# A change to a kernel

A Trainium2 kernel in raw Bass. Each change is traced through the code before it is run; then its result is given, and at the end why.

## The inputs

From the reference program:

~~~python
D_MODEL = 2048
BATCH = 1
SEQ = 256
DEPTH = 2
N_MIXERS = 3
EPS = 1e-6
SB_HEADS = 16
SB_HEAD_DIM = D_MODEL // SB_HEADS
SB_BLOCK = 128
GM_WIDTH = D_MODEL
GM_GROUPS = 16
GM_GROUP_DIM = GM_WIDTH // GM_GROUPS
GM_CHUNK = 128
RET_HEADS = 8
RET_QK_DIM = D_MODEL // RET_HEADS
RET_V_DIM = 2 * D_MODEL // RET_HEADS
RET_CHUNK = 128
ROPE_BASE = 10000.0
D_FF = -(-8 * D_MODEL // (3 * 256)) * 256
kernel_name = "hybrid_sb_gmlp_retention_trunk"
_drawn_inputs = setup_inputs
def setup_inputs(seed: int = 0) -> dict:
    key = jax.random.key(seed)
    ks = jax.random.split(key, 20)
    D, f32 = D_MODEL, jnp.float32
    n_sb = len(range(0, DEPTH, N_MIXERS))
    n_gm = len(range(1, DEPTH, N_MIXERS))
    n_ret = len(range(2, DEPTH, N_MIXERS))
    def w(k, shape, fan_in):
        return jax.random.normal(k, shape, f32) * (fan_in ** -0.5)
    def gain(k, shape):
        return 1.0 + 0.02 * jax.random.normal(k, shape, f32)
    return {
        "x": jax.random.normal(ks[0], (BATCH, SEQ, D), f32),
        "sb_norm": gain(ks[1], (n_sb, D)),
        "sb_w_qkv": w(ks[2], (n_sb, D, 3 * D), D),
        "sb_w_o": w(ks[3], (n_sb, D, D), D),
        "gm_norm": gain(ks[4], (n_gm, D)),
        "gm_w_in": w(ks[5], (n_gm, D, 2 * GM_WIDTH), D),
        "gm_v_norm": gain(ks[6], (n_gm, GM_WIDTH)),
        "gm_w_s": w(ks[7], (n_gm, GM_GROUPS, GM_CHUNK, GM_CHUNK), GM_CHUNK),
        "gm_b_s": 1.0 + 0.1 * jax.random.normal(ks[8], (n_gm, GM_GROUPS, GM_CHUNK), f32),
        "gm_w_o": w(ks[9], (n_gm, GM_WIDTH, D), GM_WIDTH),
        "ret_norm": gain(ks[10], (n_ret, D)),
        "ret_w_qkvg": w(ks[11], (n_ret, D, 6 * D), D),
        "ret_gn": gain(ks[12], (n_ret, 2 * D)),
        "ret_w_o": w(ks[13], (n_ret, 2 * D, D), 2 * D),
        "ffn_norm": gain(ks[14], (DEPTH, D)),
        "ffn_w_gate_up": w(ks[15], (DEPTH, D, 2 * D_FF), D),
        "ffn_w_down": w(ks[16], (DEPTH, D_FF, D), D_FF),
        "final_norm": gain(ks[17], (D,)),
    }
def setup_inputs(seed=0):
    import zlib
    import numpy as np
    out = dict(_drawn_inputs(seed))
    spreads = {}
    factors = {'sb_norm': 3.363,
     'gm_norm': 4.231,
     'gm_v_norm': 24.365,
     'ffn_norm': 3.083,
     'final_norm': 7.972,
     'gm_b_s': 2.741}
    for name, (base, spread) in spreads.items():
        noise = np.random.default_rng([zlib.crc32(name.encode()), seed]).standard_normal(out[name].shape)
        drawn = base * np.exp(spread * noise) if base else spread * noise
        out[name] = __import__('jax').numpy.asarray(drawn.astype(out[name].dtype))
    for name, factor in factors.items():
        out[name] = (out[name] * factor).astype(out[name].dtype)
    return out
~~~

## The kernel

This version passes the check below. Parts that the changes do not touch are left out, as marked.

~~~python
import concourse.bass as bass
from concourse import mybir
from contextlib import ExitStack
def hybrid_trunk(nc, x, sb_norm, sb_w_qkv, sb_w_o, gm_norm, gm_w_in, gm_v_norm, gm_w_s, gm_b_s, gm_w_o,
                 ffn_norm, ffn_w_gate_up, ffn_w_down, final_norm, out):
    f32 = mybir.dt.float32
    f32r = mybir.dt.float32r
    bf16 = mybir.dt.bfloat16
    ALU = mybir.AluOpType
    ACT = mybir.ActivationFunctionType
    AX = mybir.AxisListType
    P = 128
    Q = 32
    S, D = x.shape
    RT = S // P
    F = ffn_w_down.shape[1]
    CH = 512
    KD = D // P
    KF = F // P
# ... lines 20 to 25 stand in the diff
    SB_SCALE = float(DH) ** -0.5
    RING = 4
    LEAD = 3
    KP = 2
    PD = KD // KP
    PF = KF // KP
    assert PD % RING == 0 and 2 * PF % RING == 0
    AT_QKV = 0
    AT_SBO = AT_QKV + 3 * ND * PD
    AT_UP = [AT_SBO + ND * PD, 0]
    AT_DOWN = [AT_UP[0] + 2 * NF * PD, 0]
# ... lines 37 to 39 left out
    AT_DOWN[1] = AT_UP[1] + 2 * NF * PD
# ... lines 41 to 46 left out
    with ctx:
        def sb(name, shape, dt=f32):
            return ctx.enter_context(nc.sbuf_tensor(name, shape, dt))
        def sem(name):
            return ctx.enter_context(nc.semaphore(name))
# ... lines 52 to 55 left out
        w_hi = sb("w_hi", [P, RING, KP, CH], f32r)
        w_lo = sb("w_lo", [P, RING, KP, CH], f32r)
        gate = sb("gate", [P, RT, CH])
        res = sb("res", [P, RT, CH])
        gain_bc = sb("gain_bc", [P, D])
# ... lines 61 to 66 left out
        junk = sb("junk", [P, RT, CH], bf16)
        sumsq = sb("sumsq", [P, 5, RT, ND])
        total = sb("total", [P, 6, RT])
        rstd = sb("rstd", [P, 6, RT])
# ... lines 71 to 77 left out
        assert (R0 - nc.lookup_mloc(w_hi).addr) % CH == 0
        HB = KF * S * 4
        def at(name, offset, shape, dt=f32):
            return nc.alloc_sbuf_tensor_at(name, shape, dt, offset=R0 + offset)
        hid_hi = at("hid_hi", 0, [P, KF, S], f32r)
        hid_lo = at("hid_lo", HB, [P, KF, S], f32r)
        rows_first = at("rows_first", 0, [KD, P])
        FREE = KD * S * 4
# ... lines 86 to 104 stand in the diff
        vn = at("vn", HB + FREE, [P, RT, D])
        wsT = at("wsT", HB + FREE + RT * D * 4, [P, KD, P])
        ws_raw = at("ws_raw", FREE, [P, KD, P])
        u_s = at("u_s", FREE + KD * P * 4, [P, RT, CH])
        ws_cur = at("ws_cur", FREE + KD * P * 4 + CB, [P, TC, P])
        acc = ctx.enter_context(nc.psum_tensor("acc", [P, 2 * RT * CH], f32))
        tp = [ctx.enter_context(nc.psum_tensor(f"tp{i}", [P, TC * S], f32)) for i in range(2)]
        raw_loaded = [sem(f"raw_loaded{i}") for i in range(RING)]
        hi_ready, lo_ready, used = sem("hi_ready"), sem("lo_ready"), sem("used")
        consts_filled, consts_ready = sem("consts_filled"), sem("consts_ready")
        first_loaded, rows_loaded = sem("first_loaded"), sem("rows_loaded")
        rows_turned, cols_ready = sem("rows_turned"), sem("cols_ready")
        x_loaded = [sem(f"x_loaded{c}") for c in range(ND)]
        x0_rest_loaded, w0_half_loaded = sem("x0_rest_loaded"), sem("w0_half_loaded")
        half_hi, half_lo, warm_filled = sem("half_hi"), sem("half_lo"), sem("warm_filled")
        n_turned = [sem(f"n{m}_turned") for m in range(4)]
        n_hi = [sem(f"n{m}_hi") for m in range(4)]
        n_lo = [sem(f"n{m}_lo") for m in range(4)]
# ... lines 123 to 133 stand in the diff
        f_res = [sem(f"f_res{i}") for i in range(2)]
        f_turned = [sem(f"f_turned{i}") for i in range(2)]
        f_hi = [sem(f"f_hi{i}") for i in range(2)]
        f_lo = [sem(f"f_lo{i}") for i in range(2)]
        vgain_loaded, fgain_loaded, ws_loaded = sem("vgain_loaded"), sem("fgain_loaded"), sem("ws_loaded")
        ws_turned, wsT_ready, gelu_ready, stats_ready = (sem("ws_turned"), sem("wsT_ready"), sem("gelu_ready"),
                                                         sem("stats_ready"))
        vn_step, vn_ready, ws_cur_ready, mixed_ready = (sem("vn_step"), sem("vn_ready"), sem("ws_cur_ready"),
# ... lines 142 to 149 stand in the diff
            return base // RING + it * (per // RING) + p // RING + 1
        def acc_at(chunk, rt):
            return acc[:, bass.ds(half(chunk) * (RT * CH) + rt * CH, CH)]
        def acc_both(chunk):
# ... lines 154 to 157 left out
        def _(sp):
            def load_x(cs, done):
                sp.dma_start(h[:, :, cs], x[:, cs].rearrange("(r p) n -> p r n", p=P)).then_inc(done, 16)
            def load(base, it, per, p, src, k0):
                if not (base == 0 and isinstance(it, int) and it == 0 and p < RING):
                    sp.wait_ge(lo_ready, base + it * per + p - RING + 1)
                sp.dma_start(raw[:, p % RING], src[:, k0:k0 + KP, :]).then_inc(raw_loaded[p % RING], 16)
            qkv = sb_w_qkv[0].rearrange("(k p) n -> p k n", p=P)
            def qkv_body(j, first):
                for sec in range(3):
                    src = qkv[:, :, bass.ds(j * CH + sec * D, CH)]
                    for p in range(PD):
                        if first and sec == 0 and p == 0:
                            sp.dma_start(raw[:, 0, 0:KP // 2], src[:, 0:KP // 2, :]).then_inc(w0_half_loaded, 16)
                            load_x(slice(0, CH // 2), x_loaded[0])
                            sp.dma_start(raw[:, 0, KP // 2:KP], src[:, KP // 2:KP, :]).then_inc(raw_loaded[0], 16)
# ... lines 174 to 178 left out
            def square(base, w, first=0):
                src = w.rearrange("(k p) n -> p k n", p=P)
# ... lines 181 to 183 left out
            def ffn(layer):
                up = ffn_w_gate_up[layer].rearrange("(k p) n -> p k n", p=P)
                with sp.Fori(0, NF) as i:
                    for sec in range(2):
                        src = up[:, :, bass.ds(i * CH + sec * F, CH)]
# ... lines 189 to 191 left out
                with sp.Fori(0, ND // 2) as i:
                    for cc in range(2):
                        src = down[:, :, bass.ds(i * (2 * CH) + cc * CH, CH)]
# ... lines 195 to 205 left out
            for sec in range(2):
                with sp.Fori(0, ND) as c:
                    for p in range(PD):
                        load(AT_GMI + sec * ND * PD, c, PD, p, w_in[:, :, bass.ds(c * CH + (1 - sec) * D, CH)], p * KP)
# ... lines 210 to 220 stand in the diff
                         (minus_half[:, :], -0.5), (left[:, ZW:ZW + 2], 1.0)):
                nc.gpsimd.memset(t, v).then_inc(consts_filled, 1)
            pool.wait_ge(consts_filled, 6)
            def select(t, op, fill, base, pattern, mul):
# ... lines 225 to 231 left out
            for m, src in enumerate((ffn_norm[0], gm_norm[0], ffn_norm[1])):
                nc.gpsimd.dma_start(rows[m * KD:(m + 1) * KD, :],
                                    src.rearrange("(k p) -> k p", p=P)).then_inc(rows_loaded, 16)
            nc.gpsimd.dma_start(rows[3 * KD:4 * KD, :], gm_b_s[0]).then_inc(rows_loaded, 16)
            def power(m):
                pool.wait_ge(n_total[m], 1)
                nc.gpsimd.tensor_tensor(out=rstd[:, m, :], in0=total[:, m, :], in1=minus_half[:, :],
                                        op=ALU.pow).then_inc(n_rstd[m], 1)
            power(0)
            nc.gpsimd.dma_start(gain_bc[:, :], gm_v_norm[0:1, :].to_broadcast([P, D])).then_inc(vgain_loaded, 16)
            power(1)
            pool.wait_ge(used, AT_GMI)
# ... lines 244 to 254 left out
        def _(act):
# ... lines 256 to 264 left out
            def turned_gained(m, c, seen):
                act.wait_ge(n_turned[m], seen)
                for k in range(TC):
                    last = nc.scalar.activation(tile(xT_hi, c * TC + k),
                                                tp[0 if m or half(c) == 0 else 1][:, k * S:(k + 1) * S], ACT.Copy,
                                                scale=cols[:, bass.ds(c * TC + (m * KD + k), 1)])
                last.then_inc(n_hi[m], 1)
            def x_tiles_gained(ks, seen):
                act.wait_ge(n_turned[0], seen)
                for k in ks:
                    nc.scalar.activation(tile(xT_hi, k), tp[half(k // TC)][:, (k % TC) * S:(k % TC + 1) * S], ACT.Copy,
                                         scale=cols[:, k:k + 1]).then_inc(n_hi[0], 1)
            def split_half(p, n, done):
                ks = slice(n * KP // 2, (n + 1) * KP // 2)
                nc.scalar.activation(w_hi[:, p, ks], raw[:, p, ks], ACT.Copy).then_inc(done, 1)
            def squares(m, c, src):
                for r in range(RT):
                    last = nc.scalar.activation(junk[:, r], src[:, r], ACT.Square,
                                                accum_out=sumsq[:, m, r, bass.ds(c, 1)])
                last.then_inc(n_sq[m], 1)
            def carry(which, m, c):
                act.wait_ge(res_ready[which], c + 1)
                nc.scalar.activation(h[:, :, bass.ds(c * CH, CH)], res[:, :, :], ACT.Copy)
                squares(m, c, res)
# ... lines 289 to 291 left out
            def q_or_k(j, sec, dst, done, t_end):
                act.wait_ge(used, AT_QKV + j * (3 * PD) + t_end)
                if not isinstance(j, int):
                    act.wait_ge(qk_turned, j * 2 - 1 + sec)
# ... lines 296 to 334 stand in the diff
            nc.scalar.activation(cols[:, 0:KD], tp[1][:, 0:KD], ACT.Copy).then_inc(cols_ready, 1)
            act.wait_ge(cols_ready, 1)
            x_tiles_gained((0, 1), 1)
            act.wait_ge(raw_loaded[0], 16)
# ... lines 339 to 346 left out
            def qkv_round(j, with_attention):
                for t in range(3 * PD):
# ... lines 349 to 351 left out
                    if not with_attention:
                        if 3 <= t < 3 + ND:
                            c = t - 3
                            if c:
                                act.wait_ge(n_sq[0], c)
                            squares(0, c, h[:, :, c * CH:(c + 1) * CH])
                        if t == 6:
                            act.wait_ge(rows_turned, 2)
                            nc.scalar.activation(cols[:, KD:5 * KD], tp[0][:, 0:4 * KD],
                                                 ACT.Copy).then_inc(cols_ready, 1)
                    if t == PD - 1:
                        if not with_attention:
                            act.wait_ge(n_rstd[0], 1)
                        q_or_k(j, 0, q_s, q_out, PD)
# ... lines 366 to 372 stand in the diff
            with act.Fori(1, ND) as j:
                qkv_round(j, True)
            g = ND - 1
# ... lines 376 to 391 stand in the diff
                with act.Fori(first, ND) as c:
                    for p in range(PD):
                        ahead(base, c, PD, p)
                        if p == 1:
# ... lines 396 to 399 left out
            def gate_silu(layer, i):
                act.wait_ge(used, AT_UP[layer] + PD + i * (2 * PD))
                for r in range(RT):
                    last = nc.scalar.activation(gate[:, r], acc_at(0, r), ACT.Silu,
                                                scale=rstd[:, 1 + 2 * layer, r:r + 1])
                last.then_inc(gate_ready[layer], 1)
            def hidden_high(layer, i):
                act.wait_ge(f_turned[layer], i + 1)
                nc.scalar.activation(hid_hi[:, bass.ds(i * TC, TC), :],
                                     tp[1][:, :].rearrange("p (k t) -> p k t", k=TC), ACT.Copy).then_inc(f_hi[layer], 1)
# ... lines 410 to 461 left out
            def y_high(c):
                act.wait_ge(y_turned, c + 1)
                nc.scalar.activation(hid_hi[:, bass.ds(c * TC, TC), :],
                                     tp[0][:, :].rearrange("p (k t) -> p k t", k=TC), ACT.Copy).then_inc(y_hi, 1)
# ... lines 466 to 474 left out
                u_chunk(c, True)
            for p in range(PD):
                ahead(AT_GMO, 0, PD, p)
                if p == 1:
# ... lines 479 to 492 stand in the diff
                    if t == PD and it == 0:
# ... lines 494 to 507 stand in the diff
                dve.wait_ge(hi_ready, base + it * per + p + 1)
                nc.vector.tensor_tensor(w_lo[:, p % RING], raw[:, p % RING], w_hi[:, p % RING].bitcast(f32),
                                        ALU.subtract).then_inc(lo_ready, 1)
            def ahead(base, it, per, p):
                if not (base == AT_DOWN[1] and isinstance(it, int) and base + it * per + p + LEAD >= PIECES):
# ... lines 513 to 521 left out
            def x_tiles_low(ks):
                for k in ks:
                    dve.wait_ge(n_hi[0], k // 2 * 2 + 2)
                    nc.vector.scalar_tensor_tensor(
                        out=tile(xT_lo, k), in0=tp[half(k // TC)][:, (k % TC) * S:(k % TC + 1) * S],
                        scalar=cols[:, k:k + 1], in1=tile(xT_hi, k).bitcast(f32), op0=ALU.mult,
                        op1=ALU.subtract).then_inc(n_lo[0], 1)
            def split_half(p, n, ready, seen, done):
                ks = slice(n * KP // 2, (n + 1) * KP // 2)
                dve.wait_ge(ready, seen)
                nc.vector.tensor_tensor(w_lo[:, p, ks], raw[:, p, ks], w_hi[:, p, ks].bitcast(f32),
                                        ALU.subtract).then_inc(done, 1)
            def turn_res(p, ready, seen, done):
# ... lines 535 to 543 left out
                if p == 5:
                    last.then_inc(done, 1)
            def mean_square(m, seen):
                dve.wait_ge(n_sq[m], seen)
                nc.vector.tensor_reduce(out=total[:, m, :], in_=sumsq[:, m], op=ALU.add, axis=AX.X).then_inc(n_step[m], 1)
                dve.wait_ge(n_step[m], 1)
                nc.vector.tensor_scalar(total[:, m, :], total[:, m, :], 1.0 / D, EPS, ALU.mult,
                                        ALU.add).then_inc(n_total[m], 1)
            def add_residual(which, chunk, seen, dst):
# ... lines 553 to 570 stand in the diff
                units = ((0, 1), (2,), (3,), (4,), (5,), (6,), (7,))[(t - 1) % PD]
                if t % PD == 1:
                    dve.wait_ge(ready, j + 1)
                for n in units:
                    for b in (2 * (n % 2), 2 * (n % 2) + 1):
                        a = n // 2
                        last = nc.vector.transpose(
                            dst[b * Q:(b + 1) * Q, :, :].rearrange("p k (r q t) -> p k r q t", r=RT, q=4)[:, :, :, a],
# ... lines 579 to 588 stand in the diff
                nc.vector.tensor_tensor_scan(left[:, ZW - 1::-1], keep[:, ZW - 1::-1], stop[:, ZW - 1::-1], 1.0,
                                             ALU.mult, ALU.max).then_inc(scan_ready, 1)
                dve.wait_ge(scan_ready, n)
                nc.vector.tensor_tensor(prob[:, :], take[:, :], left[:, 1:ZW + 1], ALU.mult).then_inc(prod_ready, 1)
                dve.wait_ge(prod_ready, n)
                for b in (0, 2):
                    last = nc.vector.tensor_tensor(prob[:, b * P:(b + 1) * P], prob[:, b * P:(b + 1) * P], below[:, :],
                                                   ALU.mult)
                last.then_inc(prob_ready, 1)
            def o_low(g, i):
                dve.wait_ge(o_hi, g * HG + (i + 1))
# ... lines 600 to 617 stand in the diff
            x_tiles_low((0, 1))
            split_half(0, 1, hi_ready, 1, lo_ready)
            x_tiles_low((2, 3))
            split_half(1, 0, half_hi, 2, half_lo)
            split_half(1, 1, hi_ready, 2, lo_ready)
# ... lines 623 to 626 left out
            def qkv_round(j, with_attention):
                for t in range(3 * PD):
                    if t in (1, 2) and not with_attention:
                        x_tiles_low(range((t + 1) * TC, (t + 2) * TC))
                    ahead(AT_QKV, j, 3 * PD, t)
                    if t == 6 and not with_attention:
                        mean_square(0, ND)
                    if with_attention:
# ... lines 635 to 661 stand in the diff
                    gained_low(1, 0, 1)
                    dve.wait_ge(n_sq[1], 1)
                    add_residual(0, 1, AT_SBO + 2 * PD, res[:, :, :])
            def residual_rest(which, m, base, first):
                with dve.Fori(first, ND) as c:
                    for p in range(PD):
                        ahead(base, c, PD, p)
                        turn_res(p, res_ready[which], c, n_turned[m])
                        if p == 7:
                            gained_low(m, c - 1, c)
                        if p == PD - 1:
                            dve.wait_ge(n_sq[m], c)
                            add_residual(which, c, base + PD + c * PD, res[:, :, :])
            residual_rest(0, 1, AT_SBO, 2)
            def up_out(layer, i):
                dve.wait_ge(used, AT_UP[layer] + 2 * PD + i * (2 * PD))
# ... lines 678 to 763 left out
            def gated(c):
                dve.wait_ge(mixed_ready, c + 1)
                dve.wait_ge(gelu_ready, c + (ND + 1))
                for r in range(RT):
                    for g in range(TC):
                        cs = slice(g * P, (g + 1) * P)
# ... lines 770 to 806 left out
            for p in range(PD):
                ahead(AT_GMO, 0, PD, p)
                if p == 1:
                    y_low(ND - 1)
                if p == PD - 1:
                    add_residual(2, 0, AT_GMO + PD, res[:, :, :])
# ... lines 813 to 818 stand in the diff
                    last = nc.vector.tensor_tensor(h[:, r, c * CH:(c + 1) * CH], h[:, r, c * CH:(c + 1) * CH],
                                                   gain_bc[:, c * CH:(c + 1) * CH], ALU.mult)
                last.then_inc(gained, 1)
            for it in range(ND // 2):
                for t in range(2 * PF):
                    c = 2 * it + t // PF
                    ahead(AT_DOWN[1], it, 2 * PF, t)
                    if it == 0 and t < PD:
                        turn_hidden(1, NF - 1, t)
                    if it == 0 and t == PD + 1:
# ... lines 829 to 861 stand in the diff
                if first and p < 2:
                    pe.wait_ge(half_lo, p + 1)
                else:
                    pe.wait_ge(lo_ready, base + it * per + p + 1)
                for k in range(KP):
                    kt = k0 + k
                    if first:
                        if p == 0 and k == KP // 2:
                            turn_x0(1, x0_rest_loaded)
                        if p < 2 and k == KP // 2:
                            pe.wait_ge(lo_ready, p + 1)
                        pe.wait_ge(n_lo[0], kt + 1)
                    for r in range(RT):
                        rs = slice(r * P, (r + 1) * P)
                        dst = acc_at(chunk, r)
# ... lines 877 to 880 left out
                last.then_inc(used, 1)
# ... lines 882 to 889 left out
            def turn_x(c):
# ... lines 891 to 895 left out
                turn(tp[c % 2], h[:, :, c * CH:(c + 1) * CH]).then_inc(n_turned[0], 1)
# ... lines 897 to 903 left out
            def warm_up(n):
                pe.wait_ge(warm_filled, 1)
                for _ in range(n):
                    nc.tensor.matmul(acc[:, 0:CH], junk[:, 0, 0:P], junk[:, 0, :], start=True, stop=True)
            def scores(g, i):
                if i == 0:
                    pe.wait_ge(qkT_ready, g * 2 + 2)
                    pe.wait_ge(v_out, g + 1)
                else:
                    pe.wait_ge(sig_ready, g * HG + i)
                for r in range(RT):
# ... lines 915 to 923 stand in the diff
                if i:
                    pe.wait_ge(pT_ready, g * HG + i)
                for b in range(3):
                    last = nc.tensor.transpose(tp[0][:, CH + b * P:CH + (b + 1) * P], prob[:, b * P:(b + 1) * P],
                                               ident[:, :])
                last.then_inc(pT_turned, 1)
            def values(g, i):
                pe.wait_ge(pT_ready, g * HG + (i + 1))
                if i >= 2:
                    pe.wait_ge(o_lo, g * HG + (i - 1))
# ... lines 934 to 952 stand in the diff
                        t = sec * PD + p
                        if p == 0 and (with_attention or sec == 2):
                            pe.wait_ge((k_out, v_out, q_out)[sec], j + (1 if sec == 2 else 0))
                        piece(AT_QKV, j, 3 * PD, t, j * 3 + sec, p * KP, KD, xT_hi, xT_lo,
                              first=not with_attention and sec == 0)
                        if not with_attention and t < 3:
                            turn_x(1 + t)
                        if not with_attention and t == 5:
# ... lines 961 to 974 left out
            pe.wait_ge(k_out, ND)
            for s, (c, p) in enumerate(SBO_PAIR):
                if p * KP >= (ND - 1) * TC and c == 0:
                    pe.wait_ge(o_lo, p * KP + KP)
                elif s == 0:
                    pe.wait_ge(o_lo, (ND - 1) * HG)
                if p == 0 and c == 1:
# ... lines 982 to 994 stand in the diff
                with pe.Fori(first, ND) as c:
                    for p in range(PD):
                        piece(base, c, PD, p, c, p * KP, KD, hi, lo)
                    pe.wait_ge(res_ready[which], c)
            residual_rest(0, AT_SBO, hid_hi, hid_lo, 2)
            def ffn_up(layer, which):
                m = 1 + 2 * layer
                for t in range(2 * PD):
# ... lines 1003 to 1006 left out
                    if t == 1:
                        pe.wait_ge(res_ready[which], ND)
                        turn(tp[0], res).then_inc(n_turned[m], 1)
# ... lines 1010 to 1067 left out
            for p in range(PD):
                if p * KP % TC == 0:
                    pe.wait_ge(y_lo, p * KP // TC + 1)
                piece(AT_GMO, 0, PD, p, 0, p * KP, KD, hid_hi, hid_lo)
                if p == 1:
                    pe.wait_ge(y_ready, ND)
                    turn(tp[0], res).then_inc(y_turned, 1)
# ... lines 1075 to 1082 stand in the diff
                    if t == PF and it == 0:
                        pe.wait_ge(f_res[1], NF)
                    if t == PF and it > 0:
                        pe.wait_ge(res_ready[3], it * 2)
# ... lines 1087 to 1107 stand in the diff
def kernel(**inputs):
    import numpy as _np
    import concourse.bacc as _bacc
    from concourse import mybir as _mybir
# ... lines 1112 to 1127 left out
~~~

## The check

Each version is built for the chip and then run in the instruction-level simulator with its race detector on. The run must end, and the outputs must be finite and agree with the reference within bounds. A version can fail by a data race, a semaphore race, a deadlock, NaN or inf, wrong values, a read of memory that it has not written, or a refusal by the build. The simulator fills memory that was never written with NaN and refuses most reads of bytes that still belong to an earlier tile. The race detector takes semaphore waits and drains, with what follows from them, as order. Queue order serves between TensorE's matmuls and transposes, except in the row-tile case below; on another engine it does not order a compute instruction's write after an earlier compute instruction's read, whatever the distance. It also counts as data races, when nothing orders them, two engines on one PSUM bank and 32-partition quadrant, reads included; two matmuls from different row tiles of one tiling mode into one bank and quadrant; and two Pool instructions in which different Q7 cores both read or both write the same 16 partitions, the cores being counted from each operand's start partition. A wait on an engine's compute instruction covers its earlier compute instructions. Most reads of SBUF or PSUM bytes last written under another tensor's name are refused, padding included.

## Change 1, to the kernel above

~~~diff
--- before.py
+++ after.py
@@ -20,6 +20,7 @@
     ND = D // CH
     NF = F // CH
     TC = CH // P
+    A = (D - CH) // 2
     HEADS, DH = 16, D // 16
     HG = TC
     EPS = 1e-6
@@ -86,19 +87,15 @@
         CB = RT * CH * 4
         q_s = at("q_s", FREE, [P, RT, CH])
         k_s = at("k_s", FREE + CB, [P, RT, CH])
-        v_hi = at("v_hi", FREE + 2 * CB, [P, RT, CH], f32r)
-        qT_hi = at("qT_hi", FREE + 3 * CB, [P, HG, S], f32r)
-        kT_hi = at("kT_hi", FREE + 4 * CB, [P, HG, S], f32r)
-        v_lo = at("v_lo", HB + FREE + 2 * CB, [P, RT, CH], f32r)
-        qT_lo = at("qT_lo", HB + FREE + 3 * CB, [P, HG, S], f32r)
-        kT_lo = at("kT_lo", HB + FREE + 4 * CB, [P, HG, S], f32r)
+        v_f = at("v_f", FREE + 2 * CB, [P, RT, CH])
+        qT = at("qT", FREE + 3 * CB, [P, HG, S])
+        kT = at("kT", FREE + 4 * CB, [P, HG, S])
         ZW = 3 * P
         ZB = ZW * 4
         keep = at("keep", FREE + 5 * CB, [P, ZW])
         take = at("take", FREE + 5 * CB + ZB, [P, ZW])
         prob = at("prob", FREE + 5 * CB + 2 * ZB, [P, ZW])
-        probT_hi = at("probT_hi", FREE + 5 * CB + 3 * ZB, [P, ZW], f32r)
-        probT_lo = at("probT_lo", HB + FREE + 5 * CB, [P, ZW], f32r)
+        probT = at("probT", FREE + 5 * CB + 3 * ZB, [P, ZW])
         left = at("left", FREE + 5 * CB + 4 * ZB, [P, ZW + 2])
         q_t = at("q_t", HB + FREE, [P, HG, S])
         k_t = at("k_t", HB + FREE + CB, [P, HG, S])
@@ -123,11 +120,11 @@
         n_sq = [sem(f"n{m}_sq") for m in range(5)]
         n_step, n_total, n_rstd = ({m: sem(f"n{m}_{what}") for m in (0, 1, 2, 3, 5)}
                                    for what in ("step", "total", "rstd"))
-        q_out, k_out, v_high, v_out = sem("q_out"), sem("k_out"), sem("v_high"), sem("v_out")
-        qk_turned, qkT_high, qkT_ready = sem("qk_turned"), sem("qkT_high"), sem("qkT_ready")
+        q_out, k_out, v_out = sem("q_out"), sem("k_out"), sem("v_out")
+        qk_turned, qkT_ready = sem("qk_turned"), sem("qkT_ready")
         z_ready, sig_ready = sem("z_ready"), sem("sig_ready")
         scan_ready, prod_ready, prob_ready = sem("scan_ready"), sem("prod_ready"), sem("prob_ready")
-        pT_turned, pT_high, pT_ready = sem("pT_turned"), sem("pT_high"), sem("pT_ready")
+        pT_turned, pT_ready = sem("pT_turned"), sem("pT_ready")
         o_ready, o_hi, o_lo = sem("o_ready"), sem("o_hi"), sem("o_lo")
         res_ready = [sem(f"res_ready{i}") for i in range(4)]
         gate_ready = [sem(f"gate_ready{i}") for i in range(2)]
@@ -142,8 +139,9 @@
                                                         sem("mixed_ready"))
         y_ready, y_turned, y_hi, y_lo = sem("y_ready"), sem("y_turned"), sem("y_hi"), sem("y_lo")
         first_rows = sem("first_rows")
-        gained, total_r = sem("gained"), [sem("total_r0"), sem("total_r1")]
-        step_r, rstd_r = [sem("step_r0"), sem("step_r1")], [sem("rstd_r0"), sem("rstd_r1")]
+        gained, part_step, part_ready = sem("gained"), sem("part_step"), sem("part_ready")
+        last_gained, total_r = sem("last_gained"), [sem("total_r0"), sem("total_r1")]
+        rstd_r = [sem("rstd_r0"), sem("rstd_r1")]
         out_r0, out_act, out_dve, stored = sem("out_r0"), sem("out_act"), sem("out_dve"), sem("stored")
         block = ctx.enter_context(nc.Block())
         def fills(base, it, per, p):
@@ -210,11 +208,11 @@
             square(AT_GMO, gm_w_o[0])
             ffn(1)
             o = out.rearrange("(r p) n -> p r n", p=P)
-            for done, r, cs in ((out_r0, 0, slice(0, D)), (out_dve, 1, slice(0, D // 2)),
-                                (out_act, 1, slice(D // 2, D))):
-                sp.wait_ge(done, 1)
+            for done, n, r, cs in ((out_r0, 1, 0, slice(0, D)), (out_dve, 1, 1, slice(0, A)),
+                                   (out_act, 1, 1, slice(A, D - CH)), (out_dve, 2, 1, slice(D - CH, D))):
+                sp.wait_ge(done, n)
                 sp.dma_start(o[:, r, cs], h[:, r, cs]).then_inc(stored, 16)
-            sp.wait_ge(stored, 16 * 3)
+            sp.wait_ge(stored, 16 * 4)
         @block.gpsimd
         def _(pool):
             for t, v in ((ident[:, :], 0.0), (below[:, :], 1.0), (upto[:, :], 1.0), (stop[:, :], 1.0),
@@ -296,39 +294,39 @@
                 for r in range(RT):
                     last = nc.scalar.activation(dst[:, r], acc_at(j * 3 + sec, r), ACT.Copy, scale=rstd[:, 0, r:r + 1])
                 last.then_inc(done, 1)
-            def qkT_highs(g, second):
+            def qkT_copy(g, second):
                 act.wait_ge(qk_turned, g * 2 + (1 + second))
-                dst = kT_hi if second else qT_hi
-                nc.scalar.activation(dst[:, :, :], (k_t if second else q_t)[:, :, :], ACT.Copy).then_inc(qkT_high, 1)
-            def v_highs(j):
+                nc.scalar.activation((kT if second else qT)[:, :, :], (k_t if second else q_t)[:, :, :],
+                                     ACT.Copy).then_inc(qkT_ready, 1)
+            def v_scaled(j):
                 act.wait_ge(used, AT_QKV + j * (3 * PD) + 3 * PD)
                 for r in range(RT):
-                    last = nc.scalar.activation(v_hi[:, r], acc_at(j * 3 + 2, r), ACT.Copy, scale=rstd[:, 0, r:r + 1])
-                last.then_inc(v_high, 1)
+                    last = nc.scalar.activation(v_f[:, r], acc_at(j * 3 + 2, r), ACT.Copy, scale=rstd[:, 0, r:r + 1])
+                last.then_inc(v_out, 1)
             def sigmoids(g, i):
                 act.wait_ge(z_ready, g * HG + (i + 1))
                 nc.scalar.activation(keep[:, :], tp[0][:, 0:ZW], ACT.Sigmoid, scale=-SB_SCALE)
                 nc.scalar.activation(take[:, :], tp[0][:, 0:ZW], ACT.Sigmoid, scale=SB_SCALE).then_inc(sig_ready, 1)
-            def probT_high(g, i):
+            def probT_copy(g, i):
                 act.wait_ge(pT_turned, g * HG + (i + 1))
-                nc.scalar.activation(probT_hi[:, :], tp[0][:, CH:CH + ZW], ACT.Copy).then_inc(pT_high, 1)
+                nc.scalar.activation(probT[:, :], tp[0][:, CH:CH + ZW], ACT.Copy).then_inc(pT_ready, 1)
             def o_high(g, i):
                 act.wait_ge(o_ready, g * HG + (i + 1))
                 nc.scalar.activation(tile(hid_hi, g * HG + i), tp[1][:, (i % 2) * CH:(i % 2) * CH + S],
                                      ACT.Copy).then_inc(o_hi, 1)
             def attention(g, t):
                 if t == 1:
-                    qkT_highs(g, 0)
+                    qkT_copy(g, 0)
                 if t == 3:
-                    qkT_highs(g, 1)
+                    qkT_copy(g, 1)
+                for i in range(HG):
+                    if t == 5 + 4 * i:
+                        sigmoids(g, i)
                 for i in range(HG):
                     if t == 9 + 4 * i:
                         o_high(g, i)
                     if t == 7 + 4 * i:
-                        probT_high(g, i)
-                for i in range(HG):
-                    if t == 5 + 4 * i:
-                        sigmoids(g, i)
+                        probT_copy(g, i)
             act.wait_ge(w0_half_loaded, 16)
             split_half(0, 0, half_hi)
             act.wait_ge(rows_turned, 1)
@@ -366,7 +364,7 @@
                     if t == 2 * PD - 1:
                         q_or_k(j, 1, k_s, k_out, 2 * PD)
                     if t == 3 * PD - 1:
-                        v_highs(j)
+                        v_scaled(j)
                     if with_attention:
                         attention(j - 1, t)
             qkv_round(0, False)
@@ -376,16 +374,16 @@
             for s in range(2 * PD):
                 ahead(AT_SBO, 0, 2 * PD, s)
                 if s == 0:
-                    qkT_highs(g, 0)
-                    qkT_highs(g, 1)
+                    qkT_copy(g, 0)
+                    qkT_copy(g, 1)
+                for i in range(HG):
+                    if s == 2 + 2 * i:
+                        sigmoids(g, i)
                 for i in range(HG):
                     if s == 6 + 2 * i:
                         o_high(g, i)
                     if s == 4 + 2 * i:
-                        probT_high(g, i)
-                for i in range(HG):
-                    if s == 2 + 2 * i:
-                        sigmoids(g, i)
+                        probT_copy(g, i)
                 if s == 2 * PD - 1:
                     norm_chunk(0, 1, 0)
             def residual_rest(which, m, base, first):
@@ -479,14 +477,14 @@
                     y_high(ND - 1)
             residual_rest(2, 3, AT_GMO, 1)
             ffn_up(1)
+            def mean_squares(r, c):
+                return nc.scalar.activation(junk[:, r], h[:, r, c * CH:(c + 1) * CH], ACT.Square, scale=float(D) ** -0.5,
+                                            accum_out=sumsq[:, 4, r, c:c + 1])
             def final_squares(c):
                 act.wait_ge(res_ready[3], c + 1)
-                squares(4, c, h[:, :, c * CH:(c + 1) * CH])
-            def last_squares():
                 for r in range(RT):
-                    act.wait_ge(res_ready[3], ND + r)
-                    nc.scalar.activation(junk[:, r], h[:, r, (ND - 1) * CH:ND * CH], ACT.Square,
-                                         accum_out=sumsq[:, 4, r, ND - 1:ND]).then_inc(n_sq[4], 1)
+                    last = mean_squares(r, c)
+                last.then_inc(n_sq[4], 1)
             for it in range(ND // 2):
                 for t in range(2 * PF):
                     ahead(AT_DOWN[1], it, 2 * PF, t)
@@ -494,14 +492,13 @@
                         hidden_high(1, NF - 1)
                     if t == PF - 1:
                         final_squares(2 * it)
-                    if t == 2 * PF - 1:
-                        if it == 0:
-                            final_squares(1)
-                        else:
-                            last_squares()
+                    if t == 2 * PF - 1 and it == 0:
+                        final_squares(1)
+            for r in range(RT):
+                act.wait_ge(res_ready[3], ND + r)
+                mean_squares(r, ND - 1).then_inc(n_sq[4], 1)
             act.wait_ge(rstd_r[1], 1)
-            act.wait_ge(gained, ND + 1)
-            nc.scalar.activation(h[:, 1, D // 2:], h[:, 1, D // 2:], ACT.Copy, scale=rstd[:, 4, 1:2]).then_inc(out_act, 1)
+            nc.scalar.activation(h[:, 1, A:D - CH], h[:, 1, A:D - CH], ACT.Copy, scale=rstd[:, 4, 1:2]).then_inc(out_act, 1)
         @block.vector
         def _(dve):
             def split(base, it, per, p):
@@ -553,18 +550,6 @@
                 dve.wait_ge(used, seen)
                 nc.vector.tensor_tensor(dst, acc_both(chunk), h[:, :, bass.ds(chunk * CH, CH)],
                                         ALU.add).then_inc(res_ready[which], 1)
-            def v_lows(j):
-                dve.wait_ge(v_high, j + 1)
-                for r in range(RT):
-                    last = nc.vector.scalar_tensor_tensor(out=v_lo[:, r], in0=acc_at(j * 3 + 2, r),
-                                                          scalar=rstd[:, 0, r:r + 1], in1=v_hi[:, r].bitcast(f32),
-                                                          op0=ALU.mult, op1=ALU.subtract)
-                last.then_inc(v_out, 1)
-            def qkT_lows(g, second):
-                dve.wait_ge(qkT_high, g * 2 + (1 + second))
-                dst, high = (kT_lo, kT_hi) if second else (qT_lo, qT_hi)
-                nc.vector.tensor_tensor(dst[:, :, :], (k_t if second else q_t)[:, :, :],
-                                        high[:, :, :].bitcast(f32), ALU.subtract).then_inc(qkT_ready, 1)
             def turn_qk(j, t):
                 second = t > 2 * PD
                 src, dst, ready = (k_s, k_t, k_out) if second else (q_s, q_t, q_out)
@@ -579,10 +564,6 @@
                             src[a * Q:(a + 1) * Q, :, :].rearrange("p r (k q c) -> p k r q c", k=TC, q=4)[:, :, :, b])
                 if t % PD == PD - 1:
                     last.then_inc(qk_turned, 1)
-            def probT_lows(g, i):
-                dve.wait_ge(pT_high, g * HG + (i + 1))
-                nc.vector.tensor_tensor(probT_lo[:, :], tp[0][:, CH:CH + ZW], probT_hi[:, :].bitcast(f32),
-                                        ALU.subtract).then_inc(pT_ready, 1)
             def break_stick(g, i):
                 n = g * HG + (i + 1)
                 dve.wait_ge(sig_ready, n)
@@ -600,18 +581,12 @@
                 nc.vector.tensor_tensor(tile(hid_lo, g * HG + i), tp[1][:, (i % 2) * CH:(i % 2) * CH + S],
                                         tile(hid_hi, g * HG + i).bitcast(f32), ALU.subtract).then_inc(o_lo, 1)
             def attention(g, t):
-                if t == 1:
-                    qkT_lows(g, 0)
-                if t == 3:
-                    qkT_lows(g, 1)
+                for i in range(HG):
+                    if t == 5 + 4 * i:
+                        break_stick(g, i)
                 for i in range(HG):
                     if t == 9 + 4 * i:
                         o_low(g, i)
-                    if t == 7 + 4 * i:
-                        probT_lows(g, i)
-                for i in range(HG):
-                    if t == 5 + 4 * i:
-                        break_stick(g, i)
             nc.vector.memset(junk[:, :, :], 0.0).then_inc(warm_filled, 1)
             split_half(0, 0, half_hi, 1, half_lo)
             dve.wait_ge(cols_ready, 1)
@@ -635,27 +610,18 @@
                         attention(j - 1, t)
                     if t > PD and t % PD:
                         turn_qk(j, t)
-                    if t == 3 * PD - 1:
-                        if not with_attention:
-                            dve.wait_ge(n_rstd[0], 1)
-                        v_lows(j)
             qkv_round(0, False)
             with dve.Fori(1, ND) as j:
                 qkv_round(j, True)
             g = ND - 1
             for s in range(2 * PD):
                 ahead(AT_SBO, 0, 2 * PD, s)
-                if s == 0:
-                    qkT_lows(g, 0)
-                    qkT_lows(g, 1)
+                for i in range(HG):
+                    if s == 2 + 2 * i:
+                        break_stick(g, i)
                 for i in range(HG):
                     if s == 6 + 2 * i:
                         o_low(g, i)
-                    if s == 4 + 2 * i:
-                        probT_lows(g, i)
-                for i in range(HG):
-                    if s == 2 + 2 * i:
-                        break_stick(g, i)
                 if s == 2 * PD - 2:
                     add_residual(0, 0, AT_SBO + 2 * PD - 1, res[:, :, :])
                 if s == 2 * PD - 1:
@@ -813,6 +779,11 @@
             residual_rest(2, 3, AT_GMO, 1)
             ffn_up(1)
             dve.wait_ge(fgain_loaded, 16)
+            def part_mean_square():
+                nc.vector.tensor_reduce(out=total[:, 4, :], in_=sumsq[:, 4, :, 0:ND - 1], op=ALU.add,
+                                        axis=AX.X).then_inc(part_step, 1)
+                dve.wait_ge(part_step, 1)
+                nc.vector.tensor_scalar(total[:, 4, :], total[:, 4, :], EPS, None, ALU.add).then_inc(part_ready, 1)
             def gain_final(c):
                 dve.wait_ge(n_sq[4], c + 1)
                 for r in range(RT):
@@ -829,33 +800,38 @@
                         hidden_low(1, NF - 1)
                     if t % PF == 1 and c:
                         gain_final(c - 1)
+                    if t == PF + 2 and it > 0:
+                        part_mean_square()
                     if t % PF == PF - 1 and c < ND - 1:
                         add_residual(3, c, AT_DOWN[1] + (c + 1) * PF, h[:, :, c * CH:(c + 1) * CH])
             last_cs = slice((ND - 1) * CH, ND * CH)
             def last_add(r):
                 nc.vector.tensor_tensor(h[:, r, last_cs], acc_at(ND - 1, r), h[:, r, last_cs],
                                         ALU.add).then_inc(res_ready[3], 1)
-            def last_mean_square(r):
+                dve.wait_ge(res_ready[3], ND + r)
+                nc.vector.tensor_tensor(res[:, r], h[:, r, last_cs], gain_bc[:, last_cs],
+                                        ALU.mult).then_inc(last_gained, 1)
+            def last_rstd(r):
                 dve.wait_ge(n_sq[4], ND + r)
-                nc.vector.tensor_reduce(out=total[:, 4, r:r + 1], in_=sumsq[:, 4, r], op=ALU.add,
-                                        axis=AX.X).then_inc(step_r[r], 1)
-                dve.wait_ge(step_r[r], 1)
-                nc.vector.tensor_scalar(total[:, 4, r:r + 1], total[:, 4, r:r + 1], 1.0 / D, EPS, ALU.mult,
+                nc.vector.tensor_tensor(total[:, 4, r:r + 1], sumsq[:, 4, r, ND - 1:ND], total[:, 4, r:r + 1],
                                         ALU.add).then_inc(total_r[r], 1)
-                nc.vector.tensor_tensor(h[:, r, last_cs], h[:, r, last_cs], gain_bc[:, last_cs],
-                                        ALU.mult).then_inc(gained, 1)
-            dve.wait_ge(first_rows, ND // 2)
+                dve.wait_ge(rstd_r[r], 1)
+            def scaled(dst, src, r):
+                return nc.vector.tensor_scalar(dst, src, rstd[:, 4, r:r + 1], None, ALU.mult)
+            dve.wait_ge(part_ready, 1)
+            dve.wait_ge(gained, ND - 1)
+            dve.wait_ge(first_rows, 1)
             last_add(0)
-            last_mean_square(0)
+            last_rstd(0)
+            dve.wait_ge(last_gained, 1)
+            scaled(h[:, 0, 0:D - CH], h[:, 0, 0:D - CH], 0)
+            scaled(h[:, 0, last_cs], res[:, 0], 0).then_inc(out_r0, 1)
             dve.wait_ge(used, PIECES)
             last_add(1)
-            dve.wait_ge(rstd_r[0], 1)
-            dve.wait_ge(gained, ND)
-            nc.vector.tensor_scalar(h[:, 0], h[:, 0], rstd[:, 4, 0:1], None, ALU.mult).then_inc(out_r0, 1)
-            last_mean_square(1)
-            dve.wait_ge(rstd_r[1], 1)
-            nc.vector.tensor_scalar(h[:, 1, 0:D // 2], h[:, 1, 0:D // 2], rstd[:, 4, 1:2], None,
-                                    ALU.mult).then_inc(out_dve, 1)
+            last_rstd(1)
+            scaled(h[:, 1, 0:A], h[:, 1, 0:A], 1).then_inc(out_dve, 1)
+            dve.wait_ge(last_gained, 2)
+            scaled(h[:, 1, last_cs], res[:, 1], 1).then_inc(out_dve, 1)
         @block.tensor
         def _(pe):
             def piece(base, it, per, p, chunk, k0, K, hi, lo, first=False):
@@ -915,9 +891,7 @@
                     keys = (r + 1) * P
                     dst = tp[0][:, r * P:r * P + keys]
                     rs = slice(r * P, (r + 1) * P)
-                    nc.tensor.matmul(dst, qT_hi[:, i, rs], kT_hi[:, i, 0:keys], start=True, stop=False)
-                    nc.tensor.matmul(dst, qT_hi[:, i, rs], kT_lo[:, i, 0:keys], start=False, stop=False)
-                    last = nc.tensor.matmul(dst, qT_lo[:, i, rs], kT_hi[:, i, 0:keys], start=False, stop=True)
+                    last = nc.tensor.matmul(dst, qT[:, i, rs], kT[:, i, 0:keys], start=True, stop=True)
                 last.then_inc(z_ready, 1)
             def turn_prob(g, i):
                 pe.wait_ge(prob_ready, g * HG + (i + 1))
@@ -934,19 +908,17 @@
                 o = tp[1][:, (i % 2) * CH:(i % 2) * CH + S]
                 hs = slice(i * P, (i + 1) * P)
                 for n, (dst, cs) in enumerate(((o, slice(0, 2 * P)), (o[:, P:2 * P], slice(2 * P, 3 * P)))):
-                    nc.tensor.matmul(dst, v_hi[:, n, hs], probT_hi[:, cs], start=(n == 0), stop=False)
-                    nc.tensor.matmul(dst, v_hi[:, n, hs], probT_lo[:, cs], start=False, stop=False)
-                    last = nc.tensor.matmul(dst, v_lo[:, n, hs], probT_hi[:, cs], start=False, stop=(n == 1))
+                    last = nc.tensor.matmul(dst, v_f[:, n, hs], probT[:, cs], start=(n == 0), stop=(n == 1))
                 last.then_inc(o_ready, 1)
             def attention(g, t):
+                for i in range(HG):
+                    if t == 5 + 4 * i:
+                        scores(g, i)
                 for i in range(HG):
                     if t == 9 + 4 * i:
                         values(g, i)
                     if t == 7 + 4 * i:
                         turn_prob(g, i)
-                for i in range(HG):
-                    if t == 5 + 4 * i:
-                        scores(g, i)
             def qkv_round(j, with_attention):
                 for sec in range(3):
                     for p in range(PD):
@@ -982,13 +954,13 @@
                     pe.wait_ge(v_out, ND)
                 piece(AT_SBO, 0, 2 * PD, s, c, p * KP, KD, hid_hi, hid_lo)
                 for i in range(HG):
+                    if s == 2 + 2 * i:
+                        scores(g, i)
+                for i in range(HG):
                     if s == 6 + 2 * i:
                         values(g, i)
                     if s == 4 + 2 * i:
                         turn_prob(g, i)
-                for i in range(HG):
-                    if s == 2 + 2 * i:
-                        scores(g, i)
             pe.wait_ge(res_ready[0], 1)
             turn(tp[0], res).then_inc(n_turned[1], 1)
             def residual_rest(which, base, hi, lo, first):
@@ -1075,8 +1047,9 @@
             pe.wait_ge(gelu_ready, 2 * ND)
             residual_rest(2, AT_GMO, hid_hi, hid_lo, 1)
             ffn_up(1, 2)
+            ROWWISE = 2 * PF - RING
             for it in range(ND // 2):
-                for t in range(2 * PF - 2):
+                for t in range(2 * PF if it == 0 else ROWWISE):
                     p = t % PF
                     if t == PF - 2 and it == 0:
                         pe.wait_ge(f_lo[1], NF)
@@ -1087,21 +1060,22 @@
                     piece(AT_DOWN[1], it, 2 * PF, t, t // PF, p * KP, KF, hid_hi, hid_lo)
                     if t == PF + 2:
                         pe.wait_ge(res_ready[3], it * 2 + 1)
-                for r in range(RT):
-                    rs = slice(r * P, (r + 1) * P)
-                    dst = acc_at(1, r)
-                    for t in (2 * PF - 2, 2 * PF - 1):
-                        if r == 0:
-                            pe.wait_ge(lo_ready, AT_DOWN[1] + it * (2 * PF) + t + 1)
-                        for k in range(KP):
-                            kt = (t - PF) * KP + k
-                            nc.tensor.matmul(dst, hid_hi[:, kt, rs], w_hi[:, t % RING, k], start=False, stop=False)
-                            nc.tensor.matmul(dst, hid_hi[:, kt, rs], w_lo[:, t % RING, k], start=False, stop=False)
-                            last = nc.tensor.matmul(dst, hid_lo[:, kt, rs], w_hi[:, t % RING, k], start=False,
-                                                    stop=(kt == KF - 1))
-                        if r == RT - 1:
-                            last.then_inc(used, 1)
+            it = ND // 2 - 1
+            for r in range(RT):
+                rs = slice(r * P, (r + 1) * P)
+                dst = acc_at(1, r)
+                for t in range(ROWWISE, 2 * PF):
                     if r == 0:
+                        pe.wait_ge(lo_ready, AT_DOWN[1] + it * (2 * PF) + t + 1)
+                    for k in range(KP):
+                        kt = (t - PF) * KP + k
+                        nc.tensor.matmul(dst, hid_hi[:, kt, rs], w_hi[:, t % RING, k], start=False, stop=False)
+                        nc.tensor.matmul(dst, hid_hi[:, kt, rs], w_lo[:, t % RING, k], start=False, stop=False)
+                        last = nc.tensor.matmul(dst, hid_lo[:, kt, rs], w_hi[:, t % RING, k], start=False,
+                                                stop=(kt == KF - 1))
+                    if r == RT - 1:
+                        last.then_inc(used, 1)
+                    elif t == 2 * PF - 1:
                         last.then_inc(first_rows, 1)
 _INS = ["x", "sb_norm", "sb_w_qkv", "sb_w_o", "gm_norm", "gm_w_in", "gm_v_norm", "gm_w_s", "gm_b_s", "gm_w_o",
         "ffn_norm", "ffn_w_gate_up", "ffn_w_down", "final_norm"]
~~~

### Trace

1. Hunks in order.
 - Constant `A` = (2048-512)//2 = 768.
 - SBUF: the hi/lo pairs for v, qT, kT and probT become single fp32 `v_f`, `qT`, `kT`, `probT`.
 - Semaphores: `v_high`, `qkT_high`, `pT_high`, `step_r` go; `part_step`, `part_ready`, `last_gained` come.
 - SP: four output stores instead of three.
 - ACT: `qkT_copy`, `v_scaled`, `probT_copy` now increment `qkT_ready`, `v_out`, `pT_ready`. `attention` and the last-group loop run `sigmoids` before `o_high`/`probT_copy`. The final squares are scaled by D^-0.5.
 - DVE: `v_lows`, `qkT_lows`, `probT_lows` and their waits go. `break_stick` comes before `o_low`. The final-norm tail is rewritten with `part_mean_square`, `res` and `last_gained`.
 - PE: one fp32 matmul replaces three in `scores` and `values`. `scores` moves ahead of `values`/`turn_prob`. The last RING pieces go row by row, only for the last `it`.

2. Operands. `qT`, `kT`, `v_f`, `probT` are fp32 on both sides of each matmul and the output is fp32 PSUM. Each `scores` output lies inside one bank: columns 0:128, then 128:384. Each has `start=True, stop=True`; the second clears bits but no data, and nothing accumulates onto the first. In `values`, n=0 starts 256 columns and n=1 adds to columns 128:256 without start. Legal and consistent.

3. Does the removal of `v_lows` lose an order on `v_f` or `acc`? ACT's `v_scaled(j)` waits for `used` at piece 24 of round j. PE reads the old `v_f` in `values(j-1,3)` at t=21, before piece 23. PE reuses that half of `acc` only after `v_out` >= j at sec 1. `n_rstd[0]` was waited for by ACT at t=7 of round 0. Closed by `act.wait_ge(used, AT_QKV + j * (3 * PD) + 3 * PD)`.

4. Does the removal of `qkT_lows` leave `q_t` open? DVE rewrites `q_t` in round j from t=9, after `dve.wait_ge(ready, j + 1)` on `q_out`. ACT makes that increment at t=7, after `qkT_copy(j-1,0)` at t=1; a wait on an engine's compute instruction covers its earlier compute instructions. `k_t` has t=17 against `k_out` at t=15, after the copy at t=3. For `qT`/`kT`, ACT waited for `z_ready` of the earlier group's head 3 in `sigmoids`, so those PE reads are done. Both close.

5. `pT_ready` is now an ACT increment. Does `values(g,0)` still follow DVE's `o_low(g-1,2)` on bank 0 of `tp[1]`? PE's `turn_prob(g,0)` waits for `prob_ready`, from DVE's `break_stick(g,0)`, which follows all `o_low` calls of group g-1. Inside the group, `values` for i >= 2 waits for `o_lo`. Closed by `pe.wait_ge(prob_ready, g * HG + (i + 1))`.

6. The swapped order inside the rounds: `scores(i)` at t=5+4i, `turn_prob(i)` at 7+4i, `values(i)` at 9+4i. At t=9 PE issues `scores(1)`, then `values(0)`; `turn_prob(0)` was at t=7. Can `sigmoids(1)` overwrite `keep`/`take` under `break_stick(0)`? ACT waits for `z_ready` of `scores(1)`, which on PE follows `turn_prob(0)`, which waited for `prob_ready` of head 0. Ordered. `break_stick(1)` writes `prob` after `sig_ready`, hence after `scores(1)` and the `turn_prob(0)` before it. The swap is harmless here because t=7 lies strictly before t=9.

7. The last group (g=3) has a spacing of two: `scores` at s=2+2i, `turn_prob` at 4+2i, `values` at 6+2i. So `scores(1)` and `turn_prob(0)` both fall at s=4. The printed PE loop runs the block `if s == 2 + 2 * i: scores(g, i)` first, then `if s == 4 + 2 * i: turn_prob(g, i)`. At s=4 PE therefore issues `scores(3,1)`, then `turn_prob(3,0)`, the reverse of before.
 `scores(3,1)` waits only for `sig_ready` >= 13, ACT's `sigmoids(3,0)`. Its increment makes `z_ready` 14. ACT at s=4 now runs `sigmoids(3,1)` before `probT_copy(3,0)`: it waits for `z_ready` >= 14 and writes `keep` and `take`.
 DVE's `break_stick(3,0)` at s=2 reads `keep` in the scan and `take` in the product. What orders those reads before ACT's writes? The old order had ACT wait for `pT_turned` of head 0 first, and that followed `prob_ready`; that link is gone.

8. Could the weight ring supply the order? PE's piece s=4 waits for `lo_ready` of piece 4. With LEAD=3, DVE splits piece 4 at s=1, before `break_stick(3,0)` at s=2. An increment that follows `break_stick(3,0)` is piece 6's split, at s=3. PE needs piece 6 only at s=6. SP's load of piece 7 waits for `lo_ready` of piece 3, split at s=0. ACT's `ahead` body is left out; with the ring of 4, the loads and reuses it needs at s=4 reach no further than piece 4's split. The `o_lo` waits for p >= 6 with c=0 need heads of this group (14 or 16), so they cannot stand before s=4 without blocking. `v_out` is ACT's own. No order is found.

9. The same gap on `prob`. DVE's `break_stick(3,1)` waits for `sig_ready` >= 14, which follows `scores(3,1)` only. It then writes `prob` with `nc.vector.tensor_tensor(prob[:, :], take[:, :], left[:, 1:ZW + 1], ALU.mult)`. PE's `turn_prob(3,0)` reads `prob` and is issued after `scores(3,1)`. `pT_turned`, which covers those reads, is waited for by ACT only after `sigmoids(3,1)`. DVE's old wait in `probT_lows` is deleted. DVE's `ahead(4)` splits piece 7, whose needs on PE end at piece 3. So the reads by PE and the write by DVE are unordered as well. The pattern repeats at s=6 and s=8 for heads 1 and 2.

10. Deadlock in this new order? `scores(3,1)` needs `sigmoids(3,0)` from s=2; `turn_prob(3,0)` needs `break_stick(3,0)` from s=2; `values(3,0)` at s=6 needs `probT_copy` from s=4. Each wait is fed by an earlier item. None is circular.

11. The tail, briefly. `part_mean_square` at `it`=1, t=PF+2 follows `gain_final(2)`, which waited for `n_sq[4]` >= 3, so three columns of `sumsq` are written. The last squares bring `n_sq[4]` to 4 and 5, matching `ND + r`. PF=22, so the row-wise pieces are t=40..43, with kt=36..43, filling the four slots; `used` is incremented once for each. `last_add(0)` reads row block 0's bank while PE writes row block 1's other bank. ACT's slice 768:1536 is gained before `total_r[1]`, which leads to `rstd_r[1]` (Pool's lines are left out). Four stores match 16*4. No fault appears here.

12. Weighing: the tail and the rounds in the loop close. In the last group, moving `scores` ahead of `turn_prob` at equal s removes the only chain from `break_stick(3,0)` to `sigmoids(3,1)`, and from `turn_prob(3,0)` to `break_stick(3,1)`. The missing order holds on every schedule; wrong values would depend on timing. The forecast is a data race on `keep`/`take`, with `prob` behind it.

Verdict before the run: it fails with a data race (chance of passing: 4 in 100).

### Result

The version failed with a data race.

~~~text
RaceCondition: Single-core race (core 0)
WRITE(keep_57) without proper synchronization with prior op READ(keep_57) which is DVE instruction #312, but this WRITE is only synchronized with DVE instructions through #310.
Prior Instruction I-4095 : DVE TensorScalarPtr wait:S[sig_ready]>=13 out=[dt.float32@left_61_set+383:[[386, 128], [-1, 384]]] in=[dt.float32@keep_57_set+383:[[384, 128], [-1, 384]], 1, dt.float32@stop_set+383:[[384, 128], [-1, 384]]] op0=AluOpType.mult reverse0=False op1=AluOpType.max reverse1=False apply_transpose=False is_tensor_scalar_addr=False is_scalar_tensor_tensor=True is_tensor_tensor_scan=True negate_second_output=False  update:S[scan_ready]++1
Current Instruction I-2145 : ACT Activation wait:S[z_ready]>=14 out=[dt.float32@keep_57_set:[[384, 128], [1, 384]]] in=[dt.float32@tp0_set:[[1024, 128], [1, 384]], 0, -0.08838834764831845, 0] func=ActivationFunctionType.Sigmoid 
~~~

## Trying a fix

Step 7 found it: the write is `sigmoids(3,1)`, waiting for `z_ready`>=14; the read is the scan of `break_stick(3,0)`, after `sig_ready`>=13, DVE #312 against coverage through #310. PE must issue `turn_prob` before `scores`; that also cures step 9's `prob`. ACT and DVE can keep their new order.

~~~diff
--- before.py
+++ after.py
@@ -955,11 +955,11 @@
                 piece(AT_SBO, 0, 2 * PD, s, c, p * KP, KD, hid_hi, hid_lo)
                 for i in range(HG):
-                    if s == 2 + 2 * i:
-                        scores(g, i)
-                for i in range(HG):
                     if s == 6 + 2 * i:
                         values(g, i)
                     if s == 4 + 2 * i:
                         turn_prob(g, i)
+                for i in range(HG):
+                    if s == 2 + 2 * i:
+                        scores(g, i)
             pe.wait_ge(res_ready[0], 1)
             turn(tp[0], res).then_inc(n_turned[1], 1)
~~~

`z_ready` 14 now follows `turn_prob(3,0)`, which waited for `prob_ready` 13, so the reads of `keep`, `take`, `left` and `prob` precede the next writes. Heads 2 and 3 follow likewise. No count changes. ACT waits at s=4 for `scores(3,1)`, whose inputs come from s=2, so no cycle forms. The remaining risk is a hidden fault in the rewritten tail or in fp32 accuracy; the printed counts of the tail agree. Chance of passing: 88 in 100.

The patched version passed the check.

The run confirms that restoring `turn_prob` before `scores` on PE in the last group is enough; it was not run on a chip. It cures the fault with real order and gives up only PE's scores-first order there. "PE must issue" is too strong: by the printed lines, `probT_copy` before `sigmoids` on ACT would also serve, through `pT_turned`; that was not run.

## Why change 1 failed

The deciding rule is the check's: only semaphore waits and drains, with what follows from them, count as order between engines. Before the change two waits protected `keep` and `take` in the last group: ACT's on `pT_turned` ahead of the next `sigmoids`, and PE's on `prob_ready` ahead of the next `scores`. A chip is exposed too, since the Trainium skill's architecture page calls unsynced concurrent access a real hazard.

The trace in hindsight. Steps 7 and 9 decided it and hold. Step 12 is false in one clause: moving `scores` ahead of `turn_prob` did not remove the only chain. ACT's `pT_turned` wait was a second one, and the race on `keep` needed both swaps. For `prob`, DVE's wait in `probT_lows`, which step 9 names, was a third, so that gap needed both swaps and the loss of that wait ahead of `break_stick`. Step 8's search for ring order leaned on ACT's left-out `ahead` body and the left-out `SBO_PAIR`; the message settles that doubt for `keep`. Step 11 left Pool's `rstd_r` lines unseen; the patched version keeps that tail and the swap in the rounds, so the check accepts both. The second fault, `prob` in step 9, was never reported by a run; the patched version orders it by the same PE block.

To carry over. When a change reorders stages of a software pipeline that appears at two spacings, retrace each copy at the steps where two stages coincide, and ask which wait still holds a single-buffered tile's next write behind its last read.
